# A change to a kernel

A Trainium2 kernel in Tile. Each change is traced through the code before it is run; then its result is given, and at the end why.

## The inputs

From the reference program:

~~~python
D_MODEL = 1024
BATCH = 1
SEQ = 512
DEPTH = 1
N_META = 16
HGRN_DK = 128
HGRN_HEADS = D_MODEL // HGRN_DK
HGRN_DV = D_MODEL // HGRN_HEADS
HGRN_WIDTH = HGRN_HEADS * HGRN_DK
CHUNK = 64
POOL_WINDOWS = (2, 4, 8, 16)
POOL_GROUPS = len(POOL_WINDOWS)
POOL_GROUP_DIM = 128
POOL_WIDTH = POOL_GROUPS * POOL_GROUP_DIM
D_FF = -(-8 * D_MODEL // (3 * 256)) * 256
EPS = 1e-6
SPLIT_SIZES = (HGRN_WIDTH, HGRN_WIDTH, HGRN_HEADS * HGRN_DV, HGRN_HEADS * HGRN_DV,
               POOL_WIDTH, D_MODEL, D_MODEL)
SPLIT_POINTS = tuple(int(v) for v in np.cumsum(SPLIT_SIZES)[:-1])
IN_WIDTH = int(sum(SPLIT_SIZES))
kernel_name = "hgrn2_pool_gated_hybrid"
_drawn_inputs = setup_inputs
def setup_inputs(seed: int = 0) -> dict:
    key = jax.random.key(seed)
    ks = jax.random.split(key, 17)
    f32 = jnp.float32
    def w(k, shape, fan_in):
        return jax.random.normal(k, shape, f32) * (fan_in ** -0.5)
    def gain(k, shape):
        return 1.0 + 0.02 * jax.random.normal(k, shape, f32)
    return {
        "x": jax.random.normal(ks[0], (BATCH, SEQ, D_MODEL), f32),
        "meta_tokens": jax.random.normal(ks[1], (N_META, D_MODEL), f32),
        "norm_mix_g": gain(ks[2], (DEPTH, D_MODEL)),
        "w_in": w(ks[3], (DEPTH, D_MODEL, IN_WIDTH), D_MODEL),
        "lb_raw": 0.5 * jax.random.normal(ks[4], (DEPTH + 1, HGRN_WIDTH), f32),
        "hgrn_norm_g": gain(ks[5], (DEPTH, HGRN_DV)),
        "pool_w": w(ks[6], (DEPTH, POOL_GROUPS, POOL_GROUP_DIM, POOL_GROUP_DIM), POOL_GROUP_DIM),
        "pool_scale": gain(ks[7], (DEPTH, POOL_WIDTH)),
        "w_branch_a": w(ks[8], (DEPTH, HGRN_HEADS * HGRN_DV, D_MODEL), HGRN_HEADS * HGRN_DV),
        "w_branch_b": w(ks[9], (DEPTH, POOL_WIDTH, D_MODEL), POOL_WIDTH),
        "w_out": w(ks[10], (DEPTH, D_MODEL, D_MODEL), D_MODEL),
        "norm_ffn_g": gain(ks[11], (DEPTH, D_MODEL)),
        "w_ffn_gate": w(ks[12], (DEPTH, D_MODEL, D_FF), D_MODEL),
        "w_ffn_up": w(ks[13], (DEPTH, D_MODEL, D_FF), D_MODEL),
        "w_ffn_down": w(ks[14], (DEPTH, D_FF, D_MODEL), D_FF),
        "norm_final_g": gain(ks[15], (D_MODEL,)),
    }
def setup_inputs(seed=0):
    import zlib
    import numpy as np
    out = dict(_drawn_inputs(seed))
    spreads = {}
    factors = {'meta_tokens': 2.872,
     'norm_mix_g': 4.128,
     'lb_raw': 3.059,
     'hgrn_norm_g': 23.577,
     'pool_scale': 22.086,
     'norm_ffn_g': 15.952,
     'norm_final_g': 8.171}
    for name, (base, spread) in spreads.items():
        noise = np.random.default_rng([zlib.crc32(name.encode()), seed]).standard_normal(out[name].shape)
        drawn = base * np.exp(spread * noise) if base else spread * noise
        out[name] = __import__('jax').numpy.asarray(drawn.astype(out[name].dtype))
    for name, factor in factors.items():
        out[name] = (out[name] * factor).astype(out[name].dtype)
    return out
~~~

## The kernel

This version passes the check below.

~~~python
from contextlib import ExitStack
import concourse.bass as bass
import concourse.tile as tile
from concourse import mybir
from concourse.masks import make_identity
from concourse._compat import with_exitstack
F32 = mybir.dt.float32
F32R = mybir.dt.float32r
I32 = mybir.dt.int32
AF = mybir.ActivationFunctionType
ALU = mybir.AluOpType
AX = mybir.AxisListType
P = 128
D = 1024
T = 512
NM = 16
TT = T + NM
KT = D // P
NH = 8
NG = 4
NC = T // P
POOL = 512
DFF = 2816
NF = DFF // P
EPS = 1e-6
O_Q, O_F, O_I, O_OG, O_P, O_GA, O_GB = 0, 1024, 2048, 3072, 4096, 4608, 5632
def f32(ap):
    return ap.bitcast(F32)
@with_exitstack
def hybrid_layer(ctx: ExitStack, tc: tile.TileContext, x, meta_tokens, norm_mix_g, w_in, lb_raw,
                 hgrn_norm_g, pool_w, pool_scale, w_branch_a, w_branch_b, w_out, norm_ffn_g,
                 w_ffn_gate, w_ffn_up, w_ffn_down, norm_final_g, out):
    nc = tc.nc
    cst = ctx.enter_context(tc.tile_pool(name="cst", bufs=1))
    wp = ctx.enter_context(tc.tile_pool(name="wp", bufs=3))
    big = ctx.enter_context(tc.tile_pool(name="big", bufs=1))
    g4 = ctx.enter_context(tc.tile_pool(name="g4", bufs=22))
    sm = ctx.enter_context(tc.tile_pool(name="sm", bufs=2))
    psm = ctx.enter_context(tc.tile_pool(name="psm", bufs=5, space=bass.MemoryType.PSUM))
    psh = ctx.enter_context(tc.tile_pool(name="psh", bufs=3, space=bass.MemoryType.PSUM))
    w_in = w_in[0]
    w_branch_a, w_branch_b, w_out = w_branch_a[0], w_branch_b[0], w_out[0]
    w_ffn_gate, w_ffn_up, w_ffn_down = w_ffn_gate[0], w_ffn_up[0], w_ffn_down[0]
    def g4t(name, dt=F32, shape=(P, 1024)):
        return g4.tile(list(shape), dt, tag="g4", name=name)
    def t5(name, cols=T):
        return sm.tile([P, TT], F32, tag="t5", name=name, bufs=8)[:, 0:cols]
    def bank(pool, name):
        return pool.tile([P, 512], F32, tag=pool.name, name=name)
    xt = []
    for c in range(NC):
        t = g4t(f"x{c}")
        xt.append(t)
    xm = g4t("xm")
    gmb = g4t("gmb")
    prow = cst.tile([32, P], F32, name="prow")
    pw = cst.tile([P, 4, P], F32, name="pw")
    def load_x(c):
        nc.sync.dma_start(xt[c], x[0, c * P:(c + 1) * P, :])
    ident = cst.tile([P, P], F32, name="ident")
    make_identity(nc, ident)
    mhalf = cst.tile([P, 4], F32, name="mhalf")
    nc.gpsimd.memset(mhalf, -0.5)
    mask = cst.tile([P, 7, 64], F32, name="mask")
    maski = mask.bitcast(I32)
    def keep(m, nb, h, step, lo, hi):
        m = m.rearrange("p (b h) -> p b h", h=h)
        nc.gpsimd.affine_select(out=m, in_=m, compare_op=ALU.is_ge, fill=0.0, base=-lo,
                                pattern=[[-step, nb], [0, h]], channel_multiplier=1)
        nc.gpsimd.affine_select(out=m, in_=m, compare_op=ALU.is_ge, fill=0.0, base=hi,
                                pattern=[[step, nb], [0, h]], channel_multiplier=-1)
    def make_masks():
        nc.gpsimd.memset(mask, 1.0)
        keep(mask[:, 0, :], 64, 1, 2, 0, 0)
        keep(mask[:, 1, :], 64, 1, 2, 0, 0)
        keep(mask[:, 2, :], 64, 1, 2, 1, 1)
        for li, h in enumerate((2, 4, 8, 16)):
            keep(mask[:, 3 + li, :], 64 // h, h, 2 * h, 0, h - 1)
    class Weights:
        def __init__(self):
            self.src, self.raw, self.parts, self.used = [], [], [], 0
        def add(self, src, kt, cols):
            self.src.append((src, kt, cols))
        def load(self, n):
            while len(self.raw) < min(n, len(self.src)):
                i = len(self.raw)
                src, kt, cols = self.src[i]
                raw = wp.tile([P, kt, cols], F32, tag="wr", name=f"wr{i}")
                nc.sync.dma_start(raw, src.rearrange("(k p) c -> p k c", p=P))
                self.raw.append(raw)
        def split(self, n):
            n = min(n, len(self.src))
            self.load(n)
            while len(self.parts) < n:
                self.high()
                self.low()
        def high(self):
            i = len(self.parts)
            _, kt, cols = self.src[i]
            h = wp.tile([P, kt, cols], F32R, tag="wh", name=f"wh{i}")
            nc.scalar.copy(out=h, in_=self.raw[i])
            self.parts.append([h])
        def low(self, eng=nc.vector):
            i = len(self.parts) - 1
            _, kt, cols = self.src[i]
            l = wp.tile([P, kt, cols], F32R, tag="wl", name=f"wl{i}")
            eng.tensor_sub(l, self.raw[i], f32(self.parts[i][0]))
            self.parts[i].append(l)
        def get(self, ahead=1):
            i = self.used
            self.used += 1
            self.split(i + 1 + ahead)
            self.load(i + 3 + ahead)
            return self.parts[i]
    W = Weights()
    def add_rows(w, rows, c0, cols, kn):
        for r in range(0, rows, kn * P):
            W.add(w[r:r + kn * P, c0:c0 + cols], kn, cols)
    def mm3(ps, sh, sl, mh, ml, first=True, last=True):
        nc.tensor.matmul(ps, sh, mh, start=first, stop=False)
        nc.tensor.matmul(ps, sh, ml, start=False, stop=False)
        nc.tensor.matmul(ps, sl, mh, start=False, stop=last)
    def rstd_of(ss, n, dim, name, rows=P):
        r = sm.tile([P, 4], F32, tag="rstd", name=name, bufs=6)
        nc.gpsimd.tensor_scalar(out=r[:rows, :n], in0=ss[:rows], scalar1=1.0 / dim, scalar2=EPS,
                                op0=ALU.mult, op1=ALU.add)
        nc.gpsimd.tensor_tensor(out=r[:rows, :n], in0=r[:rows, :n], in1=mhalf[:rows, :n], op=ALU.pow)
        return r
    def add_branch_b(j):
        add_rows(w_in, D, O_GB + j * 256, 256, 4)
        add_rows(w_branch_b, POOL, j * 256, 256, 4)
    def add_group(g):
        for o in (O_F, O_I, O_Q):
            add_rows(w_in, D, o + g * 256, 256, 4)
    add_group(0)
    for j in range(2):
        add_rows(w_in, D, O_P + j * 256, 256, 4)
    add_group(1)
    add_branch_b(0)
    add_branch_b(1)
    add_group(2)
    add_branch_b(2)
    add_group(3)
    add_branch_b(3)
    for j in range(4):
        add_rows(w_in, D, O_OG + j * 256, 256, 4)
    for j in range(4):
        add_rows(w_in, D, O_GA + j * 256, 256, 4)
        add_rows(w_branch_a, D, j * 256, 256, 4)
    for half in range(2):
        add_rows(w_out, D, half * 512, 512, 2)
    for j in range(NF // 2):
        add_rows(w_ffn_gate, D, j * 256, 256, 4)
        add_rows(w_ffn_up, D, j * 256, 256, 4)
    for half in range(2):
        add_rows(w_ffn_down, DFF, half * 512, 512, 2)
    nTh = big.tile([P, KT, TT], F32R, tag="bigA", name="nTh")
    nTl = big.tile([P, KT, TT], F32R, tag="bigB", name="nTl")
    def squares(src, rows, name):
        sq = g4t(f"sq_{name}")
        ss = sm.tile([P, 1], F32, tag="ss", name=f"ss_{name}", bufs=4)
        nc.scalar.activation(sq[:rows], src[:rows], AF.Square, accum_out=ss[:rows])
        return rstd_of(ss, 1, D, f"r_{name}", rows)
    def scale_rows(src, r, rows, gb, name):
        n = g4t(f"n_{name}")
        for q in range(2):
            qs = slice(q * 512, (q + 1) * 512)
            nc.vector.scalar_tensor_tensor(out=n[:rows, qs], in0=src[:rows, qs], scalar=r[:rows, 0:1],
                                           in1=gb[:rows, qs], op0=ALU.mult, op1=ALU.mult)
        return n
    def norm_rows(src, rows, gb, name):
        return scale_rows(src, squares(src, rows, name), rows, gb, name)
    def transposes(n, rows, name, q, pool=psh):
        ps = bank(pool, f"tp_{name}{q}")
        for j in range(4):
            k = 4 * q + j
            nc.tensor.transpose(ps[:, j * P:j * P + rows], n[:rows, k * P:(k + 1) * P],
                                ident[:rows, :rows])
        return ps.rearrange("p (k t) -> p k t", t=P)[:, :, :rows]
    def high_part(v, rows, th, col, q):
        nc.scalar.copy(out=th[:, 4 * q:4 * q + 4, col:col + rows], in_=v)
    def low_part(v, rows, th, tl, col, q):
        nc.vector.tensor_sub(tl[:, 4 * q:4 * q + 4, col:col + rows], v,
                             f32(th[:, 4 * q:4 * q + 4, col:col + rows]))
    def to_feature_major(n, rows, th, tl, col, name):
        for q in range(2):
            v = transposes(n, rows, name, q)
            high_part(v, rows, th, col, q)
            low_part(v, rows, th, tl, col, q)
    load_x(0)
    nc.sync.dma_start(gmb, norm_mix_g[0].partition_broadcast(P))
    load_x(1)
    W.load(1)
    nc.sync.dma_start(prow[0:16], lb_raw.rearrange("l (h p) -> (l h) p", p=P))
    nc.sync.dma_start(prow[16:20], pool_scale.rearrange("l (h p) -> (l h) p", p=P))
    nc.sync.dma_start(prow[20:21], hgrn_norm_g)
    nc.sync.dma_start(prow[21:29], norm_mix_g.rearrange("l (h p) -> (l h) p", p=P))
    load_x(2)
    W.load(2)
    nc.sync.dma_start(xm[:NM], meta_tokens)
    load_x(3)
    W.load(3)
    nc.sync.dma_start(pw, pool_w[0].rearrange("g c d -> c g d"))
    par = cst.tile([P, 29], F32, name="par")
    lmx = cst.tile([P, 8], F32, name="lmx")
    le = cst.tile([P, 16], F32, name="le")
    lb = cst.tile([P, 8], F32, name="lb")
    oml = cst.tile([P, 8], F32, name="oml")
    pscale = par[:, 16:20]
    hgain = par[:, 20:21]
    def load_parameters():
        pps = bank(psm, "pps")
        nc.tensor.transpose(pps[:, 0:29], prow[0:29, :], ident[0:29, 0:29])
        nc.vector.tensor_copy(par, pps[:, 0:29])
    def parameters():
        nc.vector.tensor_tensor(lmx, par[:, 0:8], par[:, 8:16], ALU.max)
        nc.vector.tensor_sub(le[:, 0:8], par[:, 0:8], lmx)
        nc.vector.tensor_sub(le[:, 8:16], par[:, 8:16], lmx)
        nc.scalar.activation(le, le, AF.Exp)
        nc.vector.tensor_add(oml, le[:, 0:8], le[:, 8:16])
        nc.vector.reciprocal(oml, oml)
        nc.vector.tensor_mul(lb, le[:, 0:8], oml)
        nc.vector.tensor_scalar(out=oml, in0=lb, scalar1=-1.0, scalar2=1.0, op0=ALU.mult, op1=ALU.add)
    NT = lambda k: (nTh[:, k, :], nTl[:, k, :])
    def pair(hs, ls):
        def f(k):
            ts = slice((k % 2) * T, (k % 2 + 1) * T)
            return hs[k // 2][:, ts], ls[k // 2][:, ts]
        return f
    def product(name, mov, nk, done, cuts=((0, T),)):
        pss = [[bank(psm, f"pj_{name}{j}{i}")[:, 0:b - a] for i, (a, b) in enumerate(cuts)] for j in range(2)]
        for k0 in range(0, nk, 4):
            wh, wl = W.get()
            for j in range(2):
                js = slice(j * P, (j + 1) * P)
                for k in range(4):
                    mh, ml = mov(k0 + k)
                    for ps, (a, b) in zip(pss[j], cuts):
                        mm3(ps, wh[:, k, js], wl[:, k, js], mh[:, a:b], ml[:, a:b],
                            k0 + k == 0, k0 + k == nk - 1)
                    yield
                if k0 + 4 == nk:
                    done(j, pss[j])
    CUT = 256
    METAS = ((0, CUT), (CUT, TT))
    oT = [None] * NG
    grp = [None] * NG
    def load_group(g, first=False):
        F, kk, qq = g4t(f"F{g}"), g4t(f"k{g}"), g4t(f"q{g}")
        Fm = sm.tile([P, 2, NM], F32, tag="Fm", name=f"Fm{g}")
        km = sm.tile([P, 2, NM], F32, tag="km", name=f"km{g}")
        vt = big.tile([P, D], F32, tag=f"tok{g}", name=f"v{g}")
        vm = sm.tile([NM, 2 * P], F32, tag="vm", name=f"vm{g}")
        grp[g] = F, kk, qq, Fm, km, vt, vm
        def f_done(hh, ps):
            hd = 2 * g + hh
            p0, p1 = ps
            fv = F[:, hh * T:(hh + 1) * T]
            nc.scalar.activation(fv[:, 0:CUT], p0, AF.Sigmoid)
            nc.scalar.activation(fv[:, CUT:T], p1[:, 0:T - CUT], AF.Sigmoid)
            nc.scalar.activation(Fm[:, hh, :], p1[:, T - CUT:TT - CUT], AF.Sigmoid)
            for t, o in ((fv, kk[:, hh * T:(hh + 1) * T]), (Fm[:, hh, :], km[:, hh, :])):
                nc.vector.tensor_scalar(out=t, in0=t, scalar1=oml[:, hd:hd + 1],
                                        scalar2=lb[:, hd:hd + 1], op0=ALU.mult, op1=ALU.add)
                nc.vector.tensor_scalar(out=o, in0=t, scalar1=-1.0, scalar2=1.0,
                                        op0=ALU.mult, op1=ALU.add)
        if first:
            yield from first_product(f_done)
        else:
            yield from product(f"f{g}", NT, KT, f_done, METAS)
        vT = []
        def v_done(hh, ps):
            t = t5(f"vT{g}{hh}", TT)
            nc.scalar.copy(out=t[:, 0:CUT], in_=ps[0])
            nc.scalar.copy(out=t[:, CUT:TT], in_=ps[1])
            vT.append(t)
        yield from product(f"v{g}", NT, KT, v_done, METAS)
        def q_done(hh, ps):
            sg = t5(f"sgq{g}{hh}")
            nc.scalar.activation(sg, ps[0], AF.Sigmoid)
            nc.vector.tensor_mul(qq[:, hh * T:(hh + 1) * T], ps[0], sg)
        for i, _ in enumerate(product(f"q{g}", NT, KT, q_done)):
            yield
            if i in (4, 5):
                pt = bank(psh, f"pvt{g}{i}")
                for c2 in range(2):
                    for hh in range(2):
                        c = 2 * (i - 4) + c2
                        nc.tensor.transpose(pt[:, c2 * 256 + hh * P:c2 * 256 + (hh + 1) * P],
                                            vT[hh][:, c * P:(c + 1) * P], ident)
                nc.scalar.copy(out=vt[:, (i - 4) * 512:(i - 3) * 512], in_=pt)
            elif i == 6:
                pt = bank(psh, f"pvm{g}")
                for hh in range(2):
                    nc.tensor.transpose(pt[:NM, hh * P:(hh + 1) * P], vT[hh][:, T:TT], ident)
                nc.vector.tensor_copy(vm, pt[:NM, 0:2 * P])
    def first_product(done):
        pss = [[bank(psm, f"pj_f0{j}{i}")[:, 0:b - a] for i, (a, b) in enumerate(METAS)] for j in range(2)]
        order = {mybir.EngineType.PE, mybir.EngineType.Activation, mybir.EngineType.DVE, mybir.EngineType.Pool}
        mk = tc.manual_schedule(engines=order)
        mk.__enter__()
        warm = bank(psh, "warm")
        for i in range(30):
            nc.tensor.transpose(warm[:, 0:P], ident, ident)
        def hl(v, rows, col, q):
            high_part(v, rows, nTh, col, q)
            low_part(v, rows, nTh, nTl, col, q)
        def part(i, b, passes=range(3)):
            a, e = METAS[i]
            h, l = W.parts[b]
            for p in passes:
                for j in range(2):
                    js = slice(j * P, (j + 1) * P)
                    for k in range(4):
                        mh, ml = NT(4 * b + k)
                        nc.tensor.matmul(pss[j][i], (h, l, h)[p][:, k, js], (mh, mh, ml)[p][:, a:e],
                                         start=b == 0 and p == 0 and k == 0, stop=b == 1 and p == 2 and k == 3)
        r0 = squares(xt[0], P, "x0")
        r1 = squares(xt[1], P, "x1")
        n0 = scale_rows(xt[0], r0, P, gmb, "x0")
        v00 = transposes(n0, P, "x0", 0)
        v01 = transposes(n0, P, "x0", 1)
        high_part(v00, P, nTh, 0, 0)
        high_part(v01, P, nTh, 0, 1)
        n1 = scale_rows(xt[1], r1, P, gmb, "x1")
        low_part(v00, P, nTh, nTl, 0, 0)
        low_part(v01, P, nTh, nTl, 0, 1)
        W.high()
        W.low(nc.gpsimd)
        hl(transposes(n1, P, "x1", 0), P, P, 0)
        hl(transposes(n1, P, "x1", 1), P, P, 1)
        r2 = squares(xt[2], P, "x2")
        load_parameters()
        part(0, 0)
        W.high()
        W.low()
        n2_ = scale_rows(xt[2], r2, P, gmb, "x2")
        r3 = squares(xt[3], P, "x3")
        rm = squares(xm, NM, "m")
        part(0, 1, (0, 1))
        n3 = scale_rows(xt[3], r3, P, gmb, "x3")
        nm_ = g4t("n_m")
        nc.vector.tensor_scalar(out=nm_[:NM], in0=xm[:NM], scalar1=rm[:NM, 0:1], scalar2=None, op0=ALU.mult)
        v20 = transposes(n2_, P, "x2", 0)
        v21 = transposes(n2_, P, "x2", 1)
        high_part(v20, P, nTh, 2 * P, 0)
        high_part(v21, P, nTh, 2 * P, 1)
        part(0, 1, (2,))
        mt = g4t("mt")[:, 0:KT * NM].rearrange("p (k t) -> p k t", t=NM)
        tm = bank(psh, "tp_m").rearrange("p (k t) -> p k t", t=NM)[:, 0:KT, :]
        for k in range(KT):
            nc.tensor.transpose(tm[:, k, :], nm_[:NM, k * P:(k + 1) * P], ident[:NM, :NM])
        nc.vector.tensor_tensor(mt, tm, par[:, 21:29].unsqueeze(2).to_broadcast([P, KT, NM]), ALU.mult)
        nc.scalar.copy(out=nTh[:, :, T:TT], in_=mt)
        low_part(v20, P, nTh, nTl, 2 * P, 0)
        low_part(v21, P, nTh, nTl, 2 * P, 1)
        hl(transposes(n3, P, "x3", 0), P, 3 * P, 0)
        hl(transposes(n3, P, "x3", 1), P, 3 * P, 1)
        nc.vector.tensor_sub(nTl[:, :, T:TT], mt, f32(nTh[:, :, T:TT]))
        parameters()
        W.high()
        W.low()
        part(1, 0)
        part(1, 1)
        W.used = 2
        W.load(5)
        for j in range(2):
            done(j, pss[j])
        make_masks()
        mk.__exit__(None, None, None)
        yield
    def halves(ap, h):
        v = ap.rearrange("p (b two h) -> p b two h", two=2, h=h)
        return v[:, :, 0, :], v[:, :, 1, :]
    def totals(t, h, n, out):
        a, b = halves(t, 1)
        nc.vector.tensor_mul(out, a[:, :, 0], b[:, :, 0])
    def widen(t, h, k, q=None):
        a, b = halves(t, 1)
        if q is not None:
            q1 = halves(q, h)[1]
            nc.vector.tensor_tensor(q1, q1, a.to_broadcast(list(q1.shape)), ALU.mult)
        k0 = halves(k, h)[0]
        nc.vector.tensor_tensor(k0, k0, b.to_broadcast(list(k0.shape)), ALU.mult)
    def hgrn(g):
        F, kk, qq, Fm, km, vt, vm = grp[g]
        scT, Q, tt = g4t(f"scT{g}"), g4t(f"Q{g}"), g4t(f"tt{g}")
        tot = {1: F}
        off = 0
        for h in (2, 4, 8, 16, 32, 64, 128):
            tot[h] = tt[:, off:off + 1024 // h]
            off += 1024 // h
        nc.vector.tensor_mul(Q, qq, F)
        M1, M2 = g4t(f"M1{g}").rearrange("p (i c) -> p i c", c=P), g4t(f"M2{g}").rearrange("p (i c) -> p i c", c=P)
        qe, qo = halves(qq, 1)
        per = lambda ap: ap.rearrange("p (i b) h -> p i b h", i=8)
        nc.scalar.copy(out=M1[:, :, 0:64], in_=per(qe)[:, :, :, 0])
        nc.scalar.copy(out=M1[:, :, 64:P], in_=per(halves(Q, 1)[1])[:, :, :, 0])
        nc.scalar.copy(out=M2[:, :, 0:64], in_=per(qo)[:, :, :, 0])
        totals(F, 1, 1024, tot[2])
        kmf = km.rearrange("p a m -> p (a m)")
        tm = Fm.rearrange("p a m -> p (a m)")
        for h in (1, 2, 4, 8):
            widen(tm, h, kmf)
            if h < 8:
                t2 = sm.tile([P, 16 // h], F32, tag="tm", name=f"tm{g}_{h}")
                totals(tm, h, 32 // h, t2)
                tm = t2
        yield
        sc4 = scT.rearrange("p (i c) -> p i c", c=P)
        for h in (1, 2, 4, 8, 16, 32, 64):
            Mx = {1: M1, 2: M2}.get(h)
            if Mx is not None:
                pss = [bank(psh, f"psc{g}_{h}{i}") for i in range(2)]
                for i in range(8):
                    nc.tensor.matmul(pss[i // 4][:, (i % 4) * P:(i % 4 + 1) * P], kk[:, i * P:(i + 1) * P],
                                     Mx[:, i, :], start=True, stop=True)
            elif h <= 16:
                ps = bank(psh, f"psc{g}_{h}")
                q1 = halves(Q, h)[1].rearrange("p (i b) h -> p i b h", i=8)
                for i in range(8):
                    nc.tensor.matmul(ps[:, i * 64:(i + 1) * 64], kk[:, i * P:(i + 1) * P], q1[:, i],
                                     start=True, stop=True)
            else:
                ps = bank(psh, f"psc{g}_{h}")
                for i in range(8):
                    for b in range(0, P, 2 * h):
                        o = i * P + b
                        nc.tensor.matmul(ps[b:b + h, i * h:(i + 1) * h], kk[:, o:o + h],
                                         Q[:, o + h:o + 2 * h], start=True, stop=True)
            if h == 4:
                pk = bank(psh, f"pkm{g}")
                for hh in range(2):
                    nc.tensor.transpose(pk[:NM, hh * P:(hh + 1) * P], km[:, hh, :], ident)
                kmT = sm.tile([NM, 2 * P], F32, tag="kmT", name=f"kmT{g}", bufs=1)
                nc.vector.tensor_copy(kmT, pk[:NM, 0:2 * P])
            if h == 16:
                pS = bank(psh, f"pS{g}")
                for hh in range(2):
                    hs = slice(hh * P, (hh + 1) * P)
                    nc.tensor.matmul(pS[:, hs], kmT[:, hs], vm[:, hs], start=True, stop=True)
                S = sm.tile([P, 2 * P], F32, tag="S", name=f"S{g}_0", bufs=5)
                nc.vector.tensor_copy(S, pS[:, 0:2 * P])
                Ss = [S]
            widen(tot[h], h, kk, Q)
            if h > 1:
                totals(tot[h], h, 1024 // h, tot[2 * h])
            if h == 1:
                nc.scalar.copy(out=M2[:, :, 64:P].rearrange("p i (b h) -> p i b h", h=2), in_=per(halves(Q, 2)[1]))
                for i in range(2):
                    nc.vector.tensor_tensor(
                        sc4[:, 4 * i:4 * i + 4, :].rearrange("p i (b two) -> p i two b", two=2),
                        pss[i].rearrange("p (i two b) -> p i two b", i=4, two=2),
                        mask[:, 0:2, :].unsqueeze(1).to_broadcast([P, 4, 2, 64]), ALU.mult)
            elif h == 2:
                for i in range(2):
                    o = sc4[:, 4 * i:4 * i + 4, :]
                    v = pss[i].rearrange("p (i two b) -> p i two b", i=4, two=2)
                    nc.vector.copy_predicated(
                        o.rearrange("p i (b two) -> p i b two", two=2)[:, :, :, 1],
                        maski[:, 2, :].unsqueeze(1).to_broadcast([P, 4, 64]), v[:, :, 0, :])
                    nc.vector.copy_predicated(
                        o.rearrange("p i (b two h) -> p i b two h", two=2, h=2)[:, :, :, 1, :],
                        maski[:, 3, :].rearrange("p (b h) -> p b h", h=2).unsqueeze(1).to_broadcast([P, 4, 32, 2]),
                        v[:, :, 1, :].rearrange("p i (b h) -> p i b h", h=2))
            elif h <= 16:
                li = {4: 4, 8: 5, 16: 6}[h]
                nc.vector.copy_predicated(
                    sc4.rearrange("p i (b two h) -> p i b two h", two=2, h=h)[:, :, :, 1, :],
                    maski[:, li, :].rearrange("p (b h) -> p b h", h=h).unsqueeze(1).to_broadcast([P, 8, 64 // h, h]),
                    ps.rearrange("p (i b h) -> p i b h", i=8, h=h))
            else:
                for b in range(0, P, 2 * h):
                    nc.scalar.copy(out=sc4[b:b + h, :, b + h:b + 2 * h],
                                   in_=ps[b:b + h, 0:8 * h].rearrange("p (i c) -> p i c", i=8))
            yield
        khT = g4t(f"khT{g}")
        pt = [bank(psh, f"pkt{g}_{i}") for i in range(2)]
        for c in range(3):
            for hh in range(2):
                nc.tensor.transpose(pt[c // 2][:, (c % 2) * 256 + hh * P:(c % 2) * 256 + (hh + 1) * P],
                                    kk[:, hh * T + c * P:hh * T + (c + 1) * P], ident)
        nc.scalar.copy(out=khT[:, 0:512], in_=pt[0])
        nc.scalar.copy(out=khT[:, 512:768], in_=pt[1][:, 0:256])
        yield
        pU = [bank(psh, f"pU{g}_{i}") for i in range(2)]
        for c in range(3):
            for hh in range(2):
                nc.tensor.matmul(pU[c // 2][:, (c % 2) * 256 + hh * P:(c % 2) * 256 + (hh + 1) * P],
                                 khT[:, c * 256 + hh * P:c * 256 + (hh + 1) * P],
                                 vt[:, c * 256 + hh * P:c * 256 + (hh + 1) * P], start=True, stop=True)
        for c in range(3):
            S2 = sm.tile([P, 2 * P], F32, tag="S", name=f"S{g}_{c + 1}", bufs=5)
            for hh in range(2):
                hs = slice(hh * P, (hh + 1) * P)
                e = hh * 4 + c
                nc.vector.scalar_tensor_tensor(
                    out=S2[:, hs], in0=Ss[c][:, hs], scalar=tot[128][:, e:e + 1],
                    in1=pU[c // 2][:, (c % 2) * 256 + hh * P:(c % 2) * 256 + (hh + 1) * P],
                    op0=ALU.mult, op1=ALU.add)
            Ss.append(S2)
        yield
        on = g4t(f"on{g}")
        for cp in range(2):
            po = bank(psh, f"po{g}_{cp}")
            for c2 in range(2):
                c = 2 * cp + c2
                for hh in range(2):
                    dst = po[:, c2 * 256 + hh * P:c2 * 256 + (hh + 1) * P]
                    ts = slice(hh * T + c * P, hh * T + (c + 1) * P)
                    nc.tensor.matmul(dst, Q[:, ts], Ss[c][:, hh * P:(hh + 1) * P], start=True, stop=False)
                    nc.tensor.matmul(dst, scT[:, ts], vt[:, c * 256 + hh * P:c * 256 + (hh + 1) * P],
                                     start=False, stop=True)
            sq = t5(f"osq{g}_{cp}")
            nc.scalar.activation(sq, po, AF.Square)
            ss = sm.tile([P, 4], F32, tag="oss", name=f"oss{g}_{cp}")
            nc.vector.reduce_sum(ss, sq.rearrange("p (i e) -> p i e", e=P), axis=AX.X)
            r = rstd_of(ss, 4, P, f"or{g}_{cp}")
            nc.vector.tensor_tensor(on[:, cp * 512:(cp + 1) * 512].rearrange("p (i e) -> p i e", e=P),
                                    po.rearrange("p (i e) -> p i e", e=P),
                                    r[:, 0:4].unsqueeze(2).to_broadcast([P, 4, P]), ALU.mult)
        yield
        og = g4t(f"oT{g}")
        for hh in range(2):
            pt = bank(psh, f"pot{g}_{hh}")
            for c in range(4):
                nc.tensor.transpose(pt[:, c * P:(c + 1) * P], on[:, c * 256 + hh * P:c * 256 + (hh + 1) * P], ident)
            nc.scalar.activation(og[:, hh * T:(hh + 1) * T], pt, AF.Copy, scale=hgain)
        oT[g] = og
    ybh, ybl, mB = [None] * 2, [None] * 2, [None] * 4
    pls = [None] * 4
    def pool_sums(i):
        def p_done(j, ps):
            g = 2 * i + j
            win = 2 << g
            p0, p1 = ps
            u = t5(f"u{g}", TT)
            nc.scalar.copy(out=u[:, NM:NM + CUT], in_=p0)
            nc.scalar.copy(out=u[:, NM + CUT:TT], in_=p1[:, 0:T - CUT])
            nc.scalar.copy(out=u[:, 0:NM], in_=p1[:, T - CUT:TT - CUT])
            s, lo = u, 0
            for e in range(g + 1):
                st = 1 << e
                lo2 = lo + st if e < g else NM
                s2 = t5(f"us{g}_{e}", TT)
                nc.vector.tensor_add(s2[:, lo2:TT], s[:, lo2:TT], s[:, lo2 - st:TT - st])
                s, lo = s2, lo2
            pl = t5(f"pl{g}")
            nc.vector.scalar_tensor_tensor(out=pl, in0=s[:, NM:TT], scalar=1.0 / win, in1=u[:, NM:TT],
                                           op0=ALU.mult, op1=ALU.subtract)
            pls[g] = pl
        yield from product(f"p{i}", NT, KT, p_done, METAS)
    def pool_mix(i):
        ybh[i], ybl[i] = g4t(f"ybh{i}", F32R), g4t(f"ybl{i}", F32R)
        for j in range(2):
            g = 2 * i + j
            py = bank(psm, f"py{g}")
            nc.tensor.matmul(py, pw[:, g, :], pls[g], start=True, stop=True)
            yh = ybh[i][:, j * T:(j + 1) * T]
            nc.scalar.activation(yh, py, AF.Copy, scale=pscale[:, g:g + 1])
            nc.vector.scalar_tensor_tensor(out=ybl[i][:, j * T:(j + 1) * T], in0=py,
                                           scalar=pscale[:, g:g + 1], in1=f32(yh),
                                           op0=ALU.mult, op1=ALU.subtract)
            yield
    def gates(name):
        sgs = []
        def done(i, ps):
            sg = t5(f"sg{name}{i}")
            nc.scalar.activation(sg, ps[0], AF.Sigmoid)
            sgs.append(sg)
        return sgs, done
    def branch_b(j):
        sgs, done = gates(f"b{j}")
        yield from product(f"gb{j}", NT, KT, done)
        mB[j] = g4t(f"mB{j}")
        yield from product(f"b{j}", pair(ybh, ybl), 4, lambda i, ps: nc.vector.tensor_mul(
            mB[j][:, i * T:(i + 1) * T], ps[0], sgs[i]))
    yah, yal = [None] * 4, [None] * 4
    def gate_a(j):
        yah[j], yal[j] = g4t(f"yah{j}", F32R), g4t(f"yal{j}", F32R)
        def done(i, ps):
            sg, ya = t5(f"sgo{j}{i}"), t5(f"ya{j}{i}")
            ts = slice(i * T, (i + 1) * T)
            nc.scalar.activation(sg, ps[0], AF.Sigmoid)
            nc.vector.tensor_mul(ya, ps[0], sg)
            nc.vector.tensor_mul(ya, ya, oT[j][:, ts])
            nc.scalar.copy(out=yah[j][:, ts], in_=ya)
            nc.vector.tensor_sub(yal[j][:, ts], ya, f32(yah[j][:, ts]))
        yield from product(f"og{j}", NT, KT, done)
    def chain(*gens):
        for s in gens:
            yield from s
    def run(gen):
        for _ in gen:
            pass
    def weave(a, b, n):
        for _ in a:
            for _ in range(n):
                next(b, None)
        run(b)
    run(load_group(0, True))
    weave(hgrn(0), chain(pool_sums(0), pool_sums(1), pool_mix(0), load_group(1)), 7)
    weave(hgrn(1), chain(pool_mix(1), branch_b(0), branch_b(1), load_group(2)), 9)
    weave(hgrn(2), chain(branch_b(2), load_group(3)), 6)
    weave(hgrn(3), chain(branch_b(3), gate_a(0), gate_a(1), gate_a(2)), 6)
    run(gate_a(3))
    mh, ml = [None] * 4, [None] * 4
    def merge(j):
        sgs, done = gates(f"a{j}")
        yield from product(f"ga{j}", NT, KT, done)
        mh[j], ml[j] = g4t(f"mh{j}", F32R), g4t(f"ml{j}", F32R)
        def a_done(i, ps):
            ts = slice(i * T, (i + 1) * T)
            m = t5(f"m{j}{i}")
            nc.vector.tensor_mul(m, ps[0], sgs[i])
            nc.vector.tensor_add(m, m, mB[j][:, ts])
            nc.scalar.copy(out=mh[j][:, ts], in_=m)
            nc.vector.tensor_sub(ml[j][:, ts], m, f32(mh[j][:, ts]))
        yield from product(f"a{j}", pair(yah, yal), KT, a_done)
    for j in range(4):
        run(merge(j))
    def token_major(nk, st, evac, name, together=3, cut=False):
        nb = nk // 2
        for half in range(2):
            halved = cut and half == 1
            ps = [bank(psm, f"p{name}{half}_{c}") for c in range(NC)]
            p2 = bank(psh, f"p{name}_h") if halved else None
            def part(c, b, w, ends=None):
                if ends is None and halved and c == NC - 1:
                    part(c, b, w, (0, 256))
                    part(c, b, w, (256, 512))
                    return
                a, e = ends or (0, 512)
                pt = (p2 if a > 0 else ps[c])[:, 0:e - a]
                for k in range(2):
                    kk = 2 * b + k
                    sh, sl = st(kk)
                    cs = slice(c * P, (c + 1) * P)
                    first, last = kk == 0, kk == nk - 1
                    nc.tensor.matmul(pt, sh[:, cs], w[0][:, k, a:e], start=first, stop=False)
                    nc.tensor.matmul(pt, sh[:, cs], w[1][:, k, a:e], start=False, stop=False)
                    nc.tensor.matmul(pt, sl[:, cs], w[0][:, k, a:e], start=False, stop=last)
            nl = together if half == 1 else 1
            for b in range(nb - nl):
                w = W.get()
                for c in range(NC):
                    part(c, b, w)
            ws = [W.get(min(1, nl - 1 - i)) for i in range(nl)]
            for c in range(NC):
                if halved and c == NC - 1:
                    for a, pt in ((0, ps[c]), (256, p2)):
                        for i in range(nl):
                            part(c, nb - nl + i, ws[i], (a, a + 256))
                        evac(half, c, pt, a, a + 256)
                    break
                for i in range(nl):
                    part(c, nb - nl + i, ws[i])
                evac(half, c, ps[c])
    h1, xr = [], []
    for c in range(NC):
        t = g4t(f"xr{c}")
        nc.sync.dma_start(t, x[0, c * P:(c + 1) * P, :])
        xr.append(t)
        h1.append(big.tile([P, D], F32, tag=f"tok{c}", name=f"h1_{c}"))
    gfb = g4t("gfb")
    nc.sync.dma_start(gfb, norm_ffn_g[0].partition_broadcast(P))
    n2h = big.tile([P, KT, TT], F32R, tag="bigA", name="n2h")
    n2l = big.tile([P, KT, TT], F32R, tag="bigB", name="n2l")
    n2 = [None] * NC
    def ev_out(half, c, ps):
        hs = slice(half * 512, (half + 1) * 512)
        nc.vector.tensor_add(h1[c][:, hs], ps, xr[c][:, hs])
        if half == 1:
            n2[c] = norm_rows(h1[c], P, gfb, f"h{c}")
            if c > 0:
                to_feature_major(n2[c - 1], P, n2h, n2l, (c - 1) * P, f"h{c - 1}")
    token_major(KT, pair(mh, ml), ev_out, "o")
    N2 = lambda k: (n2h[:, k, :], n2l[:, k, :])
    hidh, hidl = [], []
    for j in range(NF // 2):
        sgs = []
        def g_done(i, ps):
            sg = t5(f"sf{j}{i}")
            nc.scalar.activation(sg, ps[0], AF.Silu)
            sgs.append(sg)
        if j == 0:
            ws = [W.get(1 - i) for i in range(2)]
            pss = [bank(psm, f"pj_fg0{i}") for i in range(2)]
            for a in (0, 256):
                if a:
                    to_feature_major(n2[3], P, n2h, n2l, 3 * P, "h3")
                for i in range(2):
                    for k in range(KT):
                        w, cs = ws[k // 4], slice(i * P, (i + 1) * P)
                        mv, lv = N2(k)
                        mm3(pss[i][:, a:a + 256], w[0][:, k % 4, cs], w[1][:, k % 4, cs],
                            mv[:, a:a + 256], lv[:, a:a + 256], k == 0, k == KT - 1)
            for i in range(2):
                g_done(i, [pss[i]])
        else:
            run(product(f"fg{j}", N2, KT, g_done))
        hidh.append(g4t(f"hidh{j}", F32R))
        hidl.append(g4t(f"hidl{j}", F32R))
        def u_done(i, ps):
            ts = slice(i * T, (i + 1) * T)
            hv = t5(f"hv{j}{i}")
            nc.vector.tensor_mul(hv, ps[0], sgs[i])
            nc.scalar.copy(out=hidh[j][:, ts], in_=hv)
            nc.vector.tensor_sub(hidl[j][:, ts], hv, f32(hidh[j][:, ts]))
        run(product(f"fu{j}", N2, KT, u_done))
    gnb = big.tile([P, D], F32, tag="bigA", name="gnb")
    nc.sync.dma_start(gnb, norm_final_g.partition_broadcast(P))
    fss = [cst.tile([P, 3], F32, name=f"fss{c}") for c in range(NC)]
    def finish(c, i):
        ss = sm.tile([P, 1], F32, tag="ss", name=f"fs{c}", bufs=4)
        nc.vector.tensor_add(ss, fss[c][:, 0:1], fss[c][:, i:i + 1])
        r = rstd_of(ss, 1, D, f"fr{c}")
        for q in range(2):
            qs = slice(q * 512, (q + 1) * 512)
            if q == 0 and c == NC - 1:
                nc.scalar.activation(h1[c][:, qs], h1[c][:, qs], AF.Copy, scale=r[:, 0:1])
            else:
                nc.vector.scalar_tensor_tensor(out=h1[c][:, qs], in0=h1[c][:, qs], scalar=r[:, 0:1],
                                               in1=gnb[:, qs], op0=ALU.mult, op1=ALU.mult)
            nc.sync.dma_start(out[0, c * P:(c + 1) * P, qs], h1[c][:, qs])
    def ev_down(half, c, ps, a=0, e=512):
        hs = slice(half * 512 + a, half * 512 + e)
        nc.vector.tensor_add(h1[c][:, hs], ps[:, 0:e - a], h1[c][:, hs])
        sq = t5(f"fsq{half}{c}{a}", e - a)
        i = 0 if half == 0 else 1 if a == 0 else 2
        nc.scalar.activation(sq, h1[c][:, hs], AF.Square, accum_out=fss[c][:, i:i + 1])
        if half == 0:
            if c == NC - 1:
                nc.vector.tensor_mul(h1[c][:, 0:512], h1[c][:, 0:512], gnb[:, 0:512])
        elif c < NC - 2:
            finish(c, 1)
        elif c == NC - 1 and a == 0:
            finish(c - 1, 1)
            nc.vector.tensor_add(fss[c][:, 0:1], fss[c][:, 0:1], fss[c][:, 1:2])
        elif c == NC - 1:
            finish(c, 2)
    token_major(NF, pair(hidh, hidl), ev_down, "d", cut=True)
_INS = ['x', 'meta_tokens', 'norm_mix_g', 'w_in', 'lb_raw', 'hgrn_norm_g', 'pool_w', 'pool_scale',
        'w_branch_a', 'w_branch_b', 'w_out', 'norm_ffn_g', 'w_ffn_gate', 'w_ffn_up', 'w_ffn_down',
        'norm_final_g']
_OUTS = [((1, 512, 1024), 'float32')]
def kernel(**inputs):
    import numpy as _np
    import concourse.bacc as _bacc
    import concourse.tile as _tile
    from concourse import mybir as _mybir
    from concourse.bass_utils import run_bass_kernel_spmd as _run
    nc = _bacc.Bacc("TRN2", target_bir_lowering=False, num_devices=1)
    arrays, args = {}, []
    for name in _INS:
        a = _np.ascontiguousarray(inputs[name])
        arrays[f"in_{name}_dram"] = a
        args.append(nc.dram_tensor(f"in_{name}_dram", a.shape, _mybir.dt.from_np(a.dtype), kind="ExternalInput").ap())
    for i, (shape, dtype) in enumerate(_OUTS):
        dt = _mybir.dt.from_np(_np.dtype(dtype))
        args.append(nc.dram_tensor(f"out_{i}_dram", shape, dt, kind="ExternalOutput").ap())
    with _tile.TileContext(nc) as tc:
        hybrid_layer(tc, *args)
    r = _run(nc, [arrays], core_ids=[0])
    got = tuple(r.results[0][f"out_{i}_dram"] for i in range(len(_OUTS)))
    return got[0]
~~~

## The check

Each version is built for the chip and then run in the instruction-level simulator with its race detector on. The run must end, and the outputs must be finite and agree with the reference within bounds. A version can fail by a data race, a semaphore race, a deadlock, NaN or inf, wrong values, a read of memory that it has not written, or a refusal by the build. The simulator fills memory that was never written with NaN and refuses most reads of bytes that still belong to an earlier tile. Tile gives a tile its slot at its first write; tiles of one tag take their slots in the order in which the code first writes them, while other ready work may be reordered; a deadlock over slots is found when the kernel is built. The race detector takes semaphore waits and drains, with what follows from them, as order. Queue order serves between TensorE's matmuls and transposes, except in the row-tile case below; on another engine it does not order a compute instruction's write after an earlier compute instruction's read, whatever the distance. It also counts as data races, when nothing orders them, two engines on one PSUM bank and 32-partition quadrant, reads included; two matmuls from different row tiles of one tiling mode into one bank and quadrant; and two Pool instructions in which different Q7 cores both read or both write the same 16 partitions, the cores being counted from each operand's start partition. A wait on an engine's compute instruction covers its earlier compute instructions. Most reads of SBUF or PSUM bytes last written under another tensor's name are refused, padding included.

## Change 1, to the kernel above

~~~diff
--- before.py
+++ after.py
@@ -61,21 +61,21 @@
     make_identity(nc, ident)
     mhalf = cst.tile([P, 4], F32, name="mhalf")
     nc.gpsimd.memset(mhalf, -0.5)
-    mask = cst.tile([P, 7, 64], F32, name="mask")
+    mask = cst.tile([P, 5, 16], F32, name="mask")
+    ones = cst.tile([P, 32], F32, name="ones")
+    nc.vector.memset(ones, 1.0)
     maski = mask.bitcast(I32)
-    def keep(m, nb, h, step, lo, hi):
-        m = m.rearrange("p (b h) -> p b h", h=h)
-        nc.gpsimd.affine_select(out=m, in_=m, compare_op=ALU.is_ge, fill=0.0, base=-lo,
-                                pattern=[[-step, nb], [0, h]], channel_multiplier=1)
-        nc.gpsimd.affine_select(out=m, in_=m, compare_op=ALU.is_ge, fill=0.0, base=hi,
-                                pattern=[[step, nb], [0, h]], channel_multiplier=-1)
     def make_masks():
-        nc.gpsimd.memset(mask, 1.0)
-        keep(mask[:, 0, :], 64, 1, 2, 0, 0)
-        keep(mask[:, 1, :], 64, 1, 2, 0, 0)
-        keep(mask[:, 2, :], 64, 1, 2, 1, 1)
-        for li, h in enumerate((2, 4, 8, 16)):
-            keep(mask[:, 3 + li, :], 64 // h, h, 2 * h, 0, h - 1)
+        for m, (h, step, hi) in enumerate(((1, 2, 0), (1, 2, 1), (2, 4, 1), (4, 8, 3), (8, 16, 7))):
+            wide = sm.tile([P, 4, 16], F32, tag="mw", name=f"mw{m}", bufs=1)
+            nc.gpsimd.memset(wide, 1.0)
+            v = wide.rearrange("p c (b h) -> p c b h", h=h)
+            for op_lo in (True, False):
+                nc.gpsimd.affine_select(out=v, in_=v, compare_op=ALU.is_ge, fill=0.0, base=0 if op_lo else hi,
+                                        pattern=[[-32, 4], [-step, 16 // h], [0, h]] if op_lo else
+                                        [[32, 4], [step, 16 // h], [0, h]],
+                                        channel_multiplier=1 if op_lo else -1)
+            nc.vector.reduce_sum(mask[:, m, :], wide.rearrange("p c b -> p b c"), axis=AX.X)
     class Weights:
         def __init__(self):
             self.src, self.raw, self.parts, self.used = [], [], [], 0
@@ -391,12 +391,13 @@
             tot[h] = tt[:, off:off + 1024 // h]
             off += 1024 // h
         nc.vector.tensor_mul(Q, qq, F)
-        M1, M2 = g4t(f"M1{g}").rearrange("p (i c) -> p i c", c=P), g4t(f"M2{g}").rearrange("p (i c) -> p i c", c=P)
+        M2 = g4t(f"M2{g}").rearrange("p (w c) -> p w c", c=32)
+        dS = t5(f"dS{g}", 256).rearrange("p (i c) -> p i c", c=32)
+        E = t5(f"E{g}")
         qe, qo = halves(qq, 1)
-        per = lambda ap: ap.rearrange("p (i b) h -> p i b h", i=8)
-        nc.scalar.copy(out=M1[:, :, 0:64], in_=per(qe)[:, :, :, 0])
-        nc.scalar.copy(out=M1[:, :, 64:P], in_=per(halves(Q, 1)[1])[:, :, :, 0])
-        nc.scalar.copy(out=M2[:, :, 0:64], in_=per(qo)[:, :, :, 0])
+        ke = halves(kk, 1)[0]
+        nc.vector.tensor_mul(E, qe[:, :, 0], ke[:, :, 0])
+        nc.scalar.copy(out=M2[:, :, 0:16], in_=qo[:, :, 0].rearrange("p (w b) -> p w b", b=16))
         totals(F, 1, 1024, tot[2])
         kmf = km.rearrange("p a m -> p (a m)")
         tm = Fm.rearrange("p a m -> p (a m)")
@@ -408,21 +409,24 @@
                 tm = t2
         yield
         sc4 = scT.rearrange("p (i c) -> p i c", c=P)
+        nc.gpsimd.memset(scT, 0.0)
+        wins = [(i, c) for i in range(8) for c in range(4)]
+        def masked(m, h):
+            return maski[:, m, :].rearrange("p (b h) -> p b h", h=h).unsqueeze(1).to_broadcast([P, 8, 16 // h, h])
         for h in (1, 2, 4, 8, 16, 32, 64):
-            Mx = {1: M1, 2: M2}.get(h)
-            if Mx is not None:
-                pss = [bank(psh, f"psc{g}_{h}{i}") for i in range(2)]
-                for i in range(8):
-                    nc.tensor.matmul(pss[i // 4][:, (i % 4) * P:(i % 4 + 1) * P], kk[:, i * P:(i + 1) * P],
-                                     Mx[:, i, :], start=True, stop=True)
-            elif h <= 16:
-                ps = bank(psh, f"psc{g}_{h}")
-                q1 = halves(Q, h)[1].rearrange("p (i b) h -> p i b h", i=8)
-                for i in range(8):
-                    nc.tensor.matmul(ps[:, i * 64:(i + 1) * 64], kk[:, i * P:(i + 1) * P], q1[:, i],
+            ps = bank(psh, f"psc{g}_{h}")
+            if h == 1:
+                for c in range(4):
+                    nc.tensor.matmul(ps[32 * c:32 * c + 32, 0:P], ones, E.rearrange(
+                        "p (i w b) -> p i w b", i=8, w=4)[:, :, c, :], start=True, stop=True)
+            elif h <= 8:
+                n = 32 if h == 2 else 16
+                for i, c in wins:
+                    o = (4 * i + c) * 32
+                    mv = M2[:, 4 * i + c, :] if h == 2 else halves(Q[:, o:o + 32], h)[1]
+                    nc.tensor.matmul(ps[32 * c:32 * c + 32, i * n:(i + 1) * n], kk[:, o:o + 32], mv,
                                      start=True, stop=True)
             else:
-                ps = bank(psh, f"psc{g}_{h}")
                 for i in range(8):
                     for b in range(0, P, 2 * h):
                         o = i * P + b
@@ -446,29 +450,23 @@
             if h > 1:
                 totals(tot[h], h, 1024 // h, tot[2 * h])
             if h == 1:
-                nc.scalar.copy(out=M2[:, :, 64:P].rearrange("p i (b h) -> p i b h", h=2), in_=per(halves(Q, 2)[1]))
-                for i in range(2):
-                    nc.vector.tensor_tensor(
-                        sc4[:, 4 * i:4 * i + 4, :].rearrange("p i (b two) -> p i two b", two=2),
-                        pss[i].rearrange("p (i two b) -> p i two b", i=4, two=2),
-                        mask[:, 0:2, :].unsqueeze(1).to_broadcast([P, 4, 2, 64]), ALU.mult)
-            elif h == 2:
-                for i in range(2):
-                    o = sc4[:, 4 * i:4 * i + 4, :]
-                    v = pss[i].rearrange("p (i two b) -> p i two b", i=4, two=2)
-                    nc.vector.copy_predicated(
-                        o.rearrange("p i (b two) -> p i b two", two=2)[:, :, :, 1],
-                        maski[:, 2, :].unsqueeze(1).to_broadcast([P, 4, 64]), v[:, :, 0, :])
-                    nc.vector.copy_predicated(
-                        o.rearrange("p i (b two h) -> p i b two h", two=2, h=2)[:, :, :, 1, :],
-                        maski[:, 3, :].rearrange("p (b h) -> p b h", h=2).unsqueeze(1).to_broadcast([P, 4, 32, 2]),
-                        v[:, :, 1, :].rearrange("p i (b h) -> p i b h", h=2))
-            elif h <= 16:
-                li = {4: 4, 8: 5, 16: 6}[h]
+                nc.scalar.copy(out=M2[:, :, 16:32].rearrange("p w (b h) -> p w b h", h=2),
+                               in_=halves(Q, 2)[1].rearrange("p (w b) h -> p w b h", b=8))
+                nc.vector.tensor_tensor(dS[:, :, 0:32:2], ps[:, 0:P].rearrange("p (i b) -> p i b", i=8),
+                                        mask[:, 0, :].unsqueeze(1).to_broadcast([P, 8, 16]), ALU.mult)
+            elif h <= 8:
+                v = ps[:, 0:256 if h == 2 else P].rearrange("p (i c) -> p i c", i=8)
+                if h == 2:
+                    nc.vector.tensor_tensor(dS[:, :, 1:32:2], v[:, :, 0:16],
+                                            mask[:, 1, :].unsqueeze(1).to_broadcast([P, 8, 16]), ALU.mult)
+                    v = v[:, :, 16:32]
                 nc.vector.copy_predicated(
-                    sc4.rearrange("p i (b two h) -> p i b two h", two=2, h=h)[:, :, :, 1, :],
-                    maski[:, li, :].rearrange("p (b h) -> p b h", h=h).unsqueeze(1).to_broadcast([P, 8, 64 // h, h]),
-                    ps.rearrange("p (i b h) -> p i b h", i=8, h=h))
+                    dS.rearrange("p i (b two h) -> p i b two h", two=2, h=h)[:, :, :, 1, :],
+                    masked({2: 2, 4: 3, 8: 4}[h], h), v.rearrange("p i (b h) -> p i b h", h=h))
+                if h == 8:
+                    for c in range(4):
+                        nc.scalar.copy(out=sc4[32 * c:32 * c + 32, :, 32 * c:32 * c + 32],
+                                       in_=dS[32 * c:32 * c + 32])
             else:
                 for b in range(0, P, 2 * h):
                     nc.scalar.copy(out=sc4[b:b + h, :, b + h:b + 2 * h],
~~~

### Trace

1. The hunks, in order.
- Hunk 1a: `mask` shrinks from [128,7,64] to [128,5,16]; new `ones` [128,32] in `cst`, set by a VectorE memset; `keep` is removed.
- Hunk 1b: `make_masks` builds five masks, each through a tile `wide` [128,4,16] (tag `mw`, bufs=1): GpSimd memset, two `affine_select`, then a VectorE `reduce_sum` into `mask[:, m, :]`.
- Hunk 2: `M1` is removed; `M2` is viewed as [128,32,32]; new `t5` tiles `dS` (256 columns) and `E` (512 columns); `E` = even q times even k.
- Hunk 3: GpSimd memset of `scT`; one `psh` bank per level; levels 1 to 8 use matmuls with 32 output partitions; level 16 moves to the `else` branch.
- Hunk 4: levels 1 to 8 fill `dS`; four ScalarE copies move `dS` into the diagonal 32×32 blocks of `sc4`; level 16 is evacuated by the `else` copy.

2. Masks. With `op_lo` the kept condition is p − 32c − step·b ≥ 0; otherwise hi − p + 32c + step·b ≥ 0. So step·b ≤ p − 32c ≤ step·b + hi. For m=0 (step 2, hi 0): p=0 keeps c=0, b=0; p=34 keeps c=1, b=1; p=127 is odd and keeps nothing. For m=1 (hi 1): p=127 gives p−96=31, b=15. For m=4 (step 16, hi 7, b in 0..1): p=71 gives c=2, b=0. Can two values of c keep the same (p, b), making the sum 2? The largest step·b + hi is 31 for m=1 and 29, 27, 23 for m=2..4, all below 32, so one c at most matches. The sums are 0.0 or 1.0, and the memset covers all 64 columns before the selects read them. `wide` has one slot, and each tile is released by its `reduce_sum` before the next memset needs it, so no cycle forms.

3. Level 1. `E[:, j]` = q[2j]·k[2j] per feature, read from `kk` before `widen` rewrites it; Tile tracks that read-before-write on the tile. The matmul contracts 128 partitions against `ones` (M=32) and writes `ps[32c:32c+32, 0:128]`, starts 0, 32, 64, 96. Column (i, b) holds the score of token 32c+2b with itself. Mask 0 keeps row p−32c=2b, and the product fills every even column of `dS`. This matches the old even-column result.

4. Level 2. `M2[:, w, 0:16]` holds raw odd q; `M2[:, w, 16:32]` is written in the `h == 1` branch after `widen`, before the level-2 matmuls. `kk` has been widened once: even k carries F[odd]. For odd t: s=t gives k[t]·q[t]; s=t−1 gives k[t−1]·F[t]·q[t]. Mask 1 keeps exactly these two rows, which replaces the two old paths through `M1` and mask 2. All odd columns of `dS` are then written, so all 256 columns are defined before `copy_predicated` touches them. Bank use: i=7 ends at column 256 of 512. The eight `start=True` matmuls per quadrant clear bits only, and nothing accumulates.

5. Levels 4 and 8. `halves(Q[:, o:o+32], 4)[1]` is [128,4,4], 16 columns, and n=16 agrees; h=8 gives [128,2,8]. First window o=0, middle (i=3, c=2) o=448, last o=992, ending at 1024. Output [128,8,4,4] matches `masked(3, 4)`. The four copies at `h == 8` read and write partitions starting at 0, 32, 64, 96 with 32 rows each. The memset of `scT` supplies the zeros that the removed masked multiply used to write, so no byte of `scT` is left unwritten. The values hold up to this point.

6. Level 16, matmul. The condition changed from `h <= 16` to `h <= 8`, so h=16 runs `for b in range(0, P, 2 * h)` with b = 0, 32, 64, 96: `nc.tensor.matmul(ps[b:b + h, i * h:(i + 1) * h], kk[:, o:o + h], Q[:, o + h:o + 2 * h], ...)`. Is a start at 16 or 48 produced? The step is 2h=32, so every start is a multiple of 32, with M=16. The Trainium skill page "TensorE: Matmul & The Clock Gate" states that the column tile is the output's start partition, at 0, 32, 64 or 96. All four starts are in that set. The row tile is the full 128 for all of them, and different column tiles may share a bank. The evacuation `sc4[b:b+16, :, b+16:b+32]` reads `ps[b:b+16, 0:128]`, all written. It overwrites zeros that came from `dS`: those columns' rows b..b+15 were masked to zero at levels 1 to 8, and the copy comes later on the same tile `scT`, ordered by Tile.

7. Slots of `t5` (8 bufs). `E{g}` lives until the level-1 matmuls, `dS{g}` until the `h == 8` copies. The woven generator advances n steps per yield. For g=0, n=7: `product` has 16 yields per call, with `done(0)` after yield 12 and `done(1)` after yield 16. Code order of first writes: `E0`; after 14 steps `u0`, `us0_0`, `pl0`, preceded by `dS0` at level 1; then `u1`, `us1_0`, `us1_1`, `pl1`; near step 28 `u2`, three `us2`, `pl2`; after step 32 `u3`, four `us3`, `pl3`. Level 8 is traced after 28 steps, before `done(0)` of `pool_sums(1)` at step 29. So `dS0` is released in code order before the `u2` group. While it is live the set is `dS0`, `pl0`, `u1`, two `us1`, `pl1`: six of eight. For g=1: `dS1`, `pl2`, `pl3` (freed in `pool_mix(1)`), two `sgb0`: below eight. For g=2: two `sgb2`, later `vT` tiles after step 24+16. For g=3: `sgb3`, then `sgo`, `ya`. No count reaches eight, and `g4` loses `M1`.

8. `psh` slots (3). Levels 1 and 2 now take one bank, not two. Level 16 holds `psc` and `pS`: two, as before. The level-16 bank is read only by ScalarE, levels 1 to 8 only by VectorE, so no two engines meet on it without a Tile wait.

9. Space. `mask` falls from 1792 to 320 bytes per partition; `ones` adds 128, `mw` adds 256. The total falls.

10. GpSimd neighbours. The memset of `scT` and the selects on `wide` start at partition 0 and span 128, so each Q7 core keeps its own 16 partitions. No PSUM operand goes to GpSimd. The four-entry operand `v` [128,4,16/h,h] with a three-pair pattern has matching dims; for h=1 the last dim is 1. The builder's limits on `affine_select` and on matmul starts at partition 96 are not printed.

11. Weighing. The arithmetic of levels 1 to 16 agrees with the old scores, every read has a writer under its own name, and slot counts stay below the limits. The riskiest new access is the set of float32 matmuls into `ps[96:128]` and the other 32-partition column tiles of one bank; the start partitions are multiples of 32 by `32 * c` and `range(0, P, 2 * h)`, and they share one row tile, so queue order serves. A build refusal of the fourth column tile remains the main residual risk, but no printed line shows it. The forecast is a pass.

Verdict before the run: it passes the check (chance of passing: 62 in 100).

### Result

The version passed the check. It also gave the right result on a Trainium2 chip.

## Why change 1 passed

A near version read memory that it had not written, or went out of bounds:

~~~text
RuntimeError: Attempt to read data for psum tensor psc0_16_1093 (id: 44) accessed memory that's potentially conflicting with
  - psc0_1_718 (line 49, id: 29)
~~~

From that version to this one:

~~~diff
--- before.py
+++ after.py
@@ -62,10 +62,10 @@
     mhalf = cst.tile([P, 4], F32, name="mhalf")
     nc.gpsimd.memset(mhalf, -0.5)
-    mask = cst.tile([P, 6, 16], F32, name="mask")
+    mask = cst.tile([P, 5, 16], F32, name="mask")
     ones = cst.tile([P, 32], F32, name="ones")
     nc.vector.memset(ones, 1.0)
     maski = mask.bitcast(I32)
     def make_masks():
-        for m, (h, step, hi) in enumerate(((1, 2, 0), (1, 2, 1), (2, 4, 1), (4, 8, 3), (8, 16, 7), (16, 32, 15))):
+        for m, (h, step, hi) in enumerate(((1, 2, 0), (1, 2, 1), (2, 4, 1), (4, 8, 3), (8, 16, 7))):
             wide = sm.tile([P, 4, 16], F32, tag="mw", name=f"mw{m}", bufs=1)
             nc.gpsimd.memset(wide, 1.0)
@@ -420,11 +420,10 @@
                     nc.tensor.matmul(ps[32 * c:32 * c + 32, 0:P], ones, E.rearrange(
                         "p (i w b) -> p i w b", i=8, w=4)[:, :, c, :], start=True, stop=True)
-            elif h <= 16:
+            elif h <= 8:
                 n = 32 if h == 2 else 16
-                lo = 16 if h == 16 else 32
                 for i, c in wins:
                     o = (4 * i + c) * 32
                     mv = M2[:, 4 * i + c, :] if h == 2 else halves(Q[:, o:o + 32], h)[1]
-                    nc.tensor.matmul(ps[32 * c:32 * c + lo, i * n:(i + 1) * n], kk[:, o:o + lo], mv,
+                    nc.tensor.matmul(ps[32 * c:32 * c + 32, i * n:(i + 1) * n], kk[:, o:o + 32], mv,
                                      start=True, stop=True)
             else:
@@ -456,5 +455,5 @@
                 nc.vector.tensor_tensor(dS[:, :, 0:32:2], ps[:, 0:P].rearrange("p (i b) -> p i b", i=8),
                                         mask[:, 0, :].unsqueeze(1).to_broadcast([P, 8, 16]), ALU.mult)
-            elif h <= 16:
+            elif h <= 8:
                 v = ps[:, 0:256 if h == 2 else P].rearrange("p (i c) -> p i c", i=8)
                 if h == 2:
@@ -464,6 +463,6 @@
                 nc.vector.copy_predicated(
                     dS.rearrange("p i (b two h) -> p i b two h", two=2, h=h)[:, :, :, 1, :],
-                    masked({2: 2, 4: 3, 8: 4, 16: 5}[h], h), v.rearrange("p i (b h) -> p i b h", h=h))
-                if h == 16:
+                    masked({2: 2, 4: 3, 8: 4}[h], h), v.rearrange("p i (b h) -> p i b h", h=h))
+                if h == 8:
                     for c in range(4):
                         nc.scalar.copy(out=sc4[32 * c:32 * c + 32, :, 32 * c:32 * c + 32],
~~~

The place most likely to break is the evacuation of a `psc` bank: `v = ps[:, 0:256 if h == 2 else P]` reads all 128 partitions, whatever the mask keeps. The checker's rule, named in the message, refuses a read of bytes last written under another tensor's name. So every partition of those columns must be written under this bank's name. For h = 2, 4 and 8 the matmuls write `ps[32 * c:32 * c + 32, i * n:(i + 1) * n]` for c = 0..3 and i = 0..7: 128 partitions by 256 or 128 columns, exactly what is read.

The near version kept h = 16 in this branch with `lo = 16 if h == 16 else 32`. Its matmuls wrote only partitions 0–15, 32–47, 64–79 and 96–111 of `psc0_16`. The full-height `copy_predicated` then also read the other 64 partitions, which still belonged to `psc0_1`, as the message reports.

The two `elif h <= 8` lines send level 16 to the `else` branches, where the copy reads `ps[b:b + h, 0:8 * h]`, the 16 rows by 128 columns that its matmuls wrote. The near version's mask would likely have discarded the stale rows on a chip; not run.

The trace in hindsight. Step 6 decided it: level 16 moves to the `else` branch and its copy reads only written rows. Step 5 never counted the partitions written against the 128-partition read of `v`, the near version's fault.

Step 4: "all 256 columns are defined" holds, and so does "29, 27, 23 for m=2..4" in step 2: m=2 is 4·7+1 = 29, m=3 is 8·3+3 = 27, m=4 is 16+7 = 23. Step 7 is only loose where it puts the `vT` tiles "after step 24+16": `branch_b(2)` yields 24, `f3` 16, and `vT30` comes 12 yields later, after step 52. The `h == 8` copies that release `dS2` are traced after step 24, so its slot count stands.

Step 10 left builder limits open; the build and the chip run settle the partition-96 matmuls.

To carry over. When a change narrows a matmul's output to some partitions of a pooled PSUM bank, count the partitions and columns written under that tile's name against the whole access pattern of the evacuating read. A mask on `copy_predicated` does not shrink what the checker counts as read.
